# A change to a kernel

A Trainium2 kernel in raw Bass. Each change is traced through the code before it is run; then its result is given, and at the end why.

## The inputs

From the reference program:

~~~python
D_MODEL = 1024
BATCH = 1
SEQ = 256
DEPTH = 2
DEC_BATCH = 8
DEC_SEQ = 1
PAST_LEN = 2048
PAGE_SIZE = 128
HEAD_DIM = 64
D_A = 3 * D_MODEL // 8
D_B = D_MODEL // 4
D_C = D_MODEL - D_A - D_B
N_HEADS_B = D_B // HEAD_DIM
CONV_A = 3
CONV_C = 31
CHUNK = 128
D_IN = 3 * D_A + 2 * D_B + 2 * D_C
D_PLE = 256
D_FF = 11 * D_MODEL // 4
N_EXPERTS = 8
TOP_K = 2
D_EXPERT = 2 * D_MODEL
N_DENSE = (DEPTH + 1) // 2
N_MOE = DEPTH // 2
EPS = 1e-6
kernel_name = 'hybrid_conv_chunkmlp_conformer_decoder_step'
_drawn_inputs = setup_inputs
def setup_inputs(seed: int = 0) -> dict:
    key = jax.random.key(seed)
    ks = iter(jax.random.split(key, 40))
    f32 = jnp.float32
    def nrm(shape, scale):
        return jax.random.normal(next(ks), shape, f32) * scale
    def gain(shape):
        return 1.0 + nrm(shape, 0.05)
    return {
        'x_prompt': nrm((BATCH, SEQ, D_MODEL), 1.0),
        'x_sample': nrm((DEC_BATCH, DEC_SEQ, D_MODEL), 1.0),
        'state_conv_a': nrm((DEPTH, DEC_BATCH, CONV_A - 1, D_A), 1.0),
        'state_conv_c': nrm((DEPTH, DEC_BATCH, CONV_C - 1, D_C), 1.0),
        'p_prompt': nrm((DEPTH, BATCH, SEQ, D_PLE), 1.0),
        'p_sample': nrm((DEPTH, DEC_BATCH, DEC_SEQ, D_PLE), 1.0),
        'g_mix': gain((DEPTH, D_MODEL)),
        'w_in': nrm((DEPTH, D_MODEL, D_IN), D_MODEL ** -0.5),
        'w_conv_a': nrm((DEPTH, CONV_A, D_A), CONV_A ** -0.5),
        'w_s': nrm((DEPTH, N_HEADS_B, CHUNK, CHUNK), CHUNK ** -0.5),
        'b_s': 1.0 + nrm((DEPTH, N_HEADS_B, CHUNK), 0.1),
        'g_ln_b': gain((DEPTH, D_B)),
        'b_ln_b': nrm((DEPTH, D_B), 0.02),
        'w_conv_c': nrm((DEPTH, CONV_C, D_C), CONV_C ** -0.5),
        'b_conv_c': nrm((DEPTH, D_C), 0.02),
        'g_ln_c': gain((DEPTH, D_C)),
        'b_ln_c': nrm((DEPTH, D_C), 0.02),
        'g_out': gain((DEPTH, D_MODEL)),
        'w_o': nrm((DEPTH, D_MODEL, D_MODEL), D_MODEL ** -0.5),
        'g_ffn': gain((DEPTH, D_MODEL)),
        'w_ff_gate': nrm((N_DENSE, D_MODEL, D_FF), D_MODEL ** -0.5),
        'w_ff_up': nrm((N_DENSE, D_MODEL, D_FF), D_MODEL ** -0.5),
        'w_ff_down': nrm((N_DENSE, D_FF, D_MODEL), D_FF ** -0.5),
        'w_router': nrm((N_MOE, D_MODEL, N_EXPERTS), D_MODEL ** -0.5),
        'w_ex_gate': nrm((N_MOE, N_EXPERTS, D_MODEL, D_EXPERT), D_MODEL ** -0.5),
        'w_ex_up': nrm((N_MOE, N_EXPERTS, D_MODEL, D_EXPERT), D_MODEL ** -0.5),
        'w_ex_down': nrm((N_MOE, N_EXPERTS, D_EXPERT, D_MODEL), D_EXPERT ** -0.5),
        'g_ple': gain((DEPTH, D_MODEL)),
        'w_ple_gate': nrm((DEPTH, D_MODEL, D_MODEL), D_MODEL ** -0.5),
        'w_ple_proj': nrm((DEPTH, D_PLE, D_MODEL), D_PLE ** -0.5),
        'g_final': gain((D_MODEL,)),
    }
def setup_inputs(seed=0):
    import zlib
    import numpy as np
    out = dict(_drawn_inputs(seed))
    spreads = {}
    factors = {'b_ln_b': 2.878, 'b_ln_c': 2.879, 'g_ple': 5.619}
    for name, (base, spread) in spreads.items():
        noise = np.random.default_rng([zlib.crc32(name.encode()), seed]).standard_normal(out[name].shape)
        drawn = base * np.exp(spread * noise) if base else spread * noise
        out[name] = __import__('jax').numpy.asarray(drawn.astype(out[name].dtype))
    for name, factor in factors.items():
        out[name] = (out[name] * factor).astype(out[name].dtype)
    return out
~~~

## The kernel

This version passes the check below. Parts that the changes do not touch are left out, as marked.

~~~python
from contextlib import ExitStack, nullcontext
import concourse.bass as bass
from concourse import mybir
F32 = mybir.dt.float32
F32R = mybir.dt.float32r
I32 = mybir.dt.int32
ALU = mybir.AluOpType
ACT = mybir.ActivationFunctionType
AX_X = mybir.AxisListType.X
P = 128
D_MODEL, SEQ, DEPTH, NB = 1024, 256, 2, 8
HEAD = 64
D_A, D_B = 3 * D_MODEL // 8, D_MODEL // 4
D_C = D_MODEL - D_A - D_B
# ... lines 15 to 17 left out
T = SEQ + NB
KD = D_MODEL // P
CA, CB, CC = D_A // P, D_B // P, D_C // P
# ... lines 21 to 28 left out
WBLOCKS = 32
# ... lines 30 to 34 left out
QBLOCKS = 8
QUARTERS = WBLOCKS // QBLOCKS
SPLITS = 4
# ... lines 38 to 42 left out
KH = KF // 2
# ... lines 44 to 68 left out
N_ZC, N_ZAB = 2 * CC, 3 * CA + 2 * CB
BASE = []
_at = 0
for _l in range(DEPTH):
    _b = {}
# ... lines 74 to 76 left out
        _b[_name] = _at
        _at += _n
    BASE.append(_b)
BANKS = 4
_k = {"zc": KD, "zab": KD, "pp": KP, "wo": KD, "ff": KD, "down": KH, "ff2": KD, "down2": KH, "ple": KD}
NEED = []
_t = 0
for _b in BASE:
    _ends = sorted((v, n) for n, v in _b.items())
    for _i, (_v, _n) in enumerate(_ends):
        _stop = _ends[_i + 1][0] if _i + 1 < len(_ends) else _v + KD
        for _c in range(_v, _stop):
            _t += _k[_n]
            NEED.append(-(-_t // QBLOCKS))
DENSE_Q = PRE_MOE * QUARTERS
# ... lines 92 to 103 stand in the diff
    return min(k + 1 + AHEAD, TAIL_SLOTS * QUARTERS)
def build(nc, wstream, x_in, p_in, par_in, state_in, y_out, a_prompt, a_sample, c_prompt, c_sample, v_sample):
    xn_rows = nc.dram_tensor("xn_rows", [T, ROW], F32, kind="Internal").ap()
    y_rows = nc.dram_tensor("y_rows", [1 + UNITS * CAP, D_MODEL], F32, kind="Internal").ap()
    with ExitStack() as ctx:
        def sb(name, shape, dt=F32):
            return ctx.enter_context(nc.sbuf_tensor(name, shape, dt))
        def sem(name):
            return ctx.enter_context(nc.semaphore(name))
        ring = sb("ring", [P, RING, WBLOCKS * P])
        whi = sb("whi", [P, SPLITS, QBLOCKS * P], F32R)
        wlo = sb("wlo", [P, SPLITS, QBLOCKS * P], F32R)
        gh_hi, gh_lo = (sb(f"gh_{x}", [P, KD, T], F32R) for x in ("hi", "lo"))
        hid_hi, hid_lo = (sb(f"hid_{x}", [P, KH, T], F32R) for x in ("hi", "lo"))
        gz_tile = sb("gz", [P, KD - 2, T])
# ... lines 119 to 141 left out
        ones = {d: sb(f"ones_{d}", [P, P]) for d in (D_MODEL, D_A, D_B, 1)}
        before = sb("before", [P, P])
# ... lines 144 to 150 left out
        ycat = work[:, 0:KD * T].rearrange("p (c t) -> p c t", t=T)
# ... lines 152 to 161 left out
        gz = [gz_tile[:, k, :] for k in range(KD - 2)] + [small[:, k * T:(k + 1) * T] for k in range(2)]
# ... lines 163 to 178 left out
        first = cut(TT, N_EXP)
# ... lines 180 to 202 left out
            o = PAR[name][0] + i
            return par[:, l, o:o + 1]
        def cols(l, name):
# ... lines 206 to 212 stand in the diff
        first_quarter = sem("first_quarter_landed")
        landed = [sem(f"slot_landed_{i}") for i in range(RING)]
        tail_landed = sem("second_tail_slot_landed")
        dense = {n: sem(f"{n}_dense") for n in ("hi", "lo", "used")}
        tail = {n: sem(f"{n}_tail") for n in ("hi", "lo", "used")}
        acc_ready = sem("acc_ready")
        acc_evac = sem("acc_evacuated")
        dve_step = sem("dve_step")
        stored = sem("stored")
        flag_ready = sem("flag_ready")
# ... lines 223 to 233 stand in the diff
                                 "exp_in", "exp_out", "member", "ranks", "xn_stored", "row_ids",
                                 "cleared", "logits_t", "logits_copied", "roots_turned", "row_scales", "first_scales")}
        pair_landed = sem("pair_rows_landed")
        F.update({n: sem(n) for n in ("early_turned", "early_added", "spread", "last_y", "sums_turned", "h_added", "hi_ple")})
        M = {n: sem(f"{n}_moe") for n in (
            "hi", "lo", "used", "onehot", "indexed", "slot_tok", "rows_landed", "rows_turned", "xg_hi", "xg_lo",
            "gate", "up", "silu", "htok", "turned", "hexp_hi", "hexp_lo", "down", "y_tok", "y_stored", "y_free", "moves", "first_scale", "row_scale")}
        def quarter_at(q):
            return ring[:, q // QUARTERS % RING, q % QUARTERS * (QBLOCKS * P):(q % QUARTERS + 1) * (QBLOCKS * P)]
        block = ctx.enter_context(nc.Block())
        @block.sync
        def _(sp):
            for i in range(2):
                c = slice(i * KD // 2, (i + 1) * KD // 2)
                sp.dma_start(h[:, c, :], x_in[:, c, :]).then_inc(x_loaded[i], 16)
            def layer_inputs(l):
                sp.dma_start(sta[:, :, :, :], state_in[l, :, 0:NST_A].rearrange(
                    "p (c b k) -> p c b k", c=CA, b=NB)).then_inc(loaded[l], 16)
                sp.dma_start(stc[:, :, :, :], state_in[l, :, NST_A:NST_A + NST_C].rearrange(
                    "p (c b k) -> p c b k", c=CC, b=NB)).then_inc(loaded[l], 16)
                sp.dma_start(pe_in[:, :, :], p_in[l]).then_inc(loaded[l], 16)
            def load(slot, pos, landed=landed):
                sp.dma_start(ring[:, pos], wstream[bass.ds(slot, 1)].rearrange("s p n -> p (s n)")
                             if not isinstance(slot, int) else wstream[slot]).then_inc(
                                 landed[pos] if isinstance(landed, list) else landed, 16)
            sp.dma_start(par[:, 0, :], par_in[0]).then_inc(par_loaded[0], 16)
            n = QBLOCKS * P
            sp.dma_start(ring[:, 0, 0:n], wstream[0][:, 0:n]).then_inc(first_quarter, 16)
            sp.dma_start(ring[:, 0, n:], wstream[0][:, n:]).then_inc(landed[0], 16)
            layer_inputs(0)
            for s in range(1, RING):
                load(s, s)
            def wait_consumed(slot):
                qs = range(slot * QUARTERS, (slot + 1) * QUARTERS)
# ... lines 268 to 275 stand in the diff
                    load(s, s % RING)
            middle = PRE_MOE // 2
            dense_slots(RING, middle)
            sp.wait_ge(acc_ready, BASE[0]["pp"] + KD)
            sp.wait_ge(L[0]["glu"], 2 * CC)
            sp.dma_start(par[:, 1, :], par_in[1]).then_inc(par_loaded[1], 16)
            layer_inputs(1)
            dense_slots(middle, PRE_MOE)
            def unit_slots(e, base, js):
                for j in js:
                    sp.wait_ge(M["lo"], base * QUARTERS + QUARTERS * (j + 1 - RING))
                    load(e * UNIT_SLOTS + (PRE_MOE + j), j % RING)
            def tail_slots(slots_before):
                for j in range(TAIL_SLOTS):
                    sp.wait_ge(M["lo"], QUARTERS * (slots_before + j + 1 - RING))
# ... lines 291 to 294 left out
            sp.wait_ge(F["row_scales"], 1)
            for j in range(TT):
                sp.wait_ge(F["ntok"], 2 * TT)
                sp.dma_start(xn_rows[j * P:j * P + TOKS[j], :], ntok[j][0:TOKS[j], :]).then_inc(F["xn_stored"], 16)
# ... lines 299 to 301 left out
            sp.wait_ge(flag_ready, 1)
            some = sp.value_load(flag[0:1, 0:1], min_val=0, max_val=1)
            with sp.If(some > 0):
                for r in range(1, ROUNDS):
                    for j in range(RING):
                        sp.wait_ge(M["lo"], QUARTERS * (r * N_EXP * UNIT_SLOTS + j + 1 - RING))
                        load(PRE_MOE + j, j)
                    with sp.Fori(0, N_EXP - 1) as u:
# ... lines 310 to 312 left out
            with sp.If(some < 1):
                tail_slots(N_EXP * UNIT_SLOTS)
            for c in range(0, KD, 4):
                sp.wait_ge(F["y_fin"], min(c + 4, KD - Y_POOL))
                if c:
                    sp.wait_ge(y_pool, Y_POOL)
                sp.dma_start(y_out[:, c:c + 4, :], ycat[:, c:c + 4, :]).then_inc(y_out_stored, 16)
            sp.wait_ge(y_out_stored, 2 * 16)
# ... lines 321 to 327 stand in the diff
            pool.memset(before[:, :], 1.0).then_inc(consts, 1)
            pool.memset(lt8[:, :, :], 1.0).then_inc(consts, 1)
            pool.memset(apad[:, :, 0:TAPS_A - 1], 0.0).then_inc(consts, 1)
            pool.memset(cpad[:, :, 0:TAPS_C - 1], 0.0).then_inc(consts, 1)
            pool.iota(iota[:, :], [[1, CAP]], base=0, channel_multiplier=0,
                      allow_small_or_imprecise_dtypes=True).then_inc(consts, 1)
            pool.iota(slot_info[:, :, :, 0], [[P, TT], [0, UNITS + 1]], base=0, channel_multiplier=1,
# ... lines 335 to 349 stand in the diff
                                   pattern=[[0, NHEAD], [1, P]], channel_multiplier=-1).then_inc(S["w_sT"], 1)
# ... lines 351 to 358 stand in the diff
                pool.wait_ge(stored, 80 * (l + 1))
                pool.nop().then_inc(S["tails"], 1)
            pool.wait_ge(acc_ready, BASE[1]["wo"] + KD)
# ... lines 362 to 370 left out
            def move_rows(first, end):
                with pool.Fori(first, end) as u:
# ... lines 373 to 385 left out
            def sum_rows(ids, units, landed_before):
                for i in range(2):
                    if i:
                        pool.wait_ge(pair_landed, landed_before + 16 * TT)
                    for j in range(TT):
                        pool.indirect_dma_start(out=y_sum[j][0:TOKS[j], :], out_offset=None,
                                                in_=y_rows[0:1 + units * CAP, :],
                                                in_offset=bass.IndirectOffsetOnAxis(ap=ids[0:TOKS[j], i, j:j + 1], axis=0),
                                                compute_op=ALU.add if i else ALU.bypass).then_inc(pair_landed, 16)
# ... lines 395 to 413 left out
            for k in range(KD - Y_POOL, KD):
                pool.tensor_tensor(ycat[:, k, :], ycat[:, k, :], rstd[:, :], ALU.mult).then_inc(y_pool, 1)
            pool.wait_ge(stored, 16 * 5 * DEPTH)
# ... lines 417 to 468 left out
        def experts(pe, S, first, end):
# ... lines 470 to 511 left out
            with nullcontext(first) if last_unit else pe.Fori(first, end) as u:
                for q in range(UNIT_Q):
# ... lines 514 to 524 left out
                    pe.wait_ge(S["lo"], UNIT_Q * u + (q + 1))
# ... lines 526 to 555 left out
        def _(pe):
            at = [0]
            def block_of(S, q, w):
                return (whi[:, q % SPLITS, w * P:(w + 1) * P], wlo[:, q % SPLITS, w * P:(w + 1) * P])
            def project_fp32(first_chunk, n_chunks, rows, waits=None):
                for i in range(n_chunks):
                    c = first_chunk + i
                    if c >= BANKS:
                        pe.wait_ge(acc_evac, c - BANKS + 1)
                    for k in range(len(rows)):
                        q, w = divmod(at[0], QBLOCKS)
                        s = q // QUARTERS
                        assert in_fp32(q)
                        if at[0] == 0:
                            pe.wait_ge(first_quarter, 16)
                        elif at[0] % WBLOCKS == 0 or at[0] == QBLOCKS or (w == 0 and not in_fp32(q - 1)):
                            pe.wait_ge(landed[s % RING], 16 * (s // RING + 1))
                        if i == 0 and waits:
                            pe.wait_ge(waits, k + 1)
                        mm = pe.matmul(bank[c % BANKS][:, 0:T], quarter_at(q)[:, w * P:(w + 1) * P], rows[k],
# ... lines 576 to 582 stand in the diff
                        pe.wait_ge(acc_evac, c - BANKS + 1)
# ... lines 584 to 597 stand in the diff
                            mm.then_inc(S["used"], 1)
                        pe.matmul(out, wh, lo[k], start=False, stop=False)
                        mm = pe.matmul(out, wl, hi[k], start=False, stop=(k == len(hi) - 1))
                        at[0] += 1
                        if k == len(hi) - 1:
                            mm.then_inc(acc_ready, 1)
                        if after:
                            after(k)
            def average(out, d, srcs, signal, waits=None):
                for k, s in enumerate(srcs):
                    if waits:
                        pe.wait_ge(waits[0], waits[1] + k)
                    mm = pe.matmul(out[:, 0:T], ones[d][:, :], s, start=(k == 0), stop=(k == len(srcs) - 1))
                mm.then_inc(signal, 1)
            sums = [0]
            def average_of_sum(signal, ready, n=KD - 1):
                sums[0] += n - 1
                pe.wait_ge(sq_sum, sums[0])
                pe.matmul(bank[4][:, 0:T], ones[D_MODEL][:, :], sq[:, 0, :], start=True, stop=False)
                for k in range(n, KD):
                    pe.wait_ge(ready, k + 1)
                    mm = pe.matmul(bank[4][:, 0:T], ones[D_MODEL][:, :], sq[:, k, :], start=False, stop=(k == KD - 1))
                mm.then_inc(signal, 1)
            def both(a, b, n):
# ... lines 622 to 645 stand in the diff
                        mm = pe.transpose(bank[5][:, (t * CB + c) * P:(t * CB + c + 1) * P],
                                          lnb[:, c, t * P:(t + 1) * P], ident[:, :])
                mm.then_inc(S["vt"], 1)
                average_c = [cv[:, c, :] for c in range(CC)]
# ... lines 650 to 652 left out
                project_fp32(B["pp"], BANKS, [pe_in[:, k, :] for k in range(KP)])
                pe.wait_ge(S["vtok"], 1)
                pe.wait_ge(S["w_sT"], 1)
                wsT = cols(l, "w_sT").rearrange("p (h t) -> p h t", t=P)
# ... lines 657 to 663 left out
                average(bank[5], D_C, [sq[:, CA + CB + c, :] for c in range(CC)], S["variance"])
# ... lines 665 to 667 left out
                group_norm(0, D_A, range(CA))
                pe.wait_ge(S["root_v"], 2)
                group_norm(1, D_B, range(CA, CA + CB))
                project_fp32(B["pp"] + BANKS, KD - BANKS, [pe_in[:, k, :] for k in range(KP)])
                group_norm(2, D_C, range(CA + CB, KD))
                for k in range(KD):
# ... lines 674 to 680 stand in the diff
                    route_chunk(pe, KD - 1)
                    route(pe)
                if l:
                    average(bank[4], D_MODEL, [sq[:, k, :] for k in range(KD)], S["ms"], (S["sq_ffn"], 1))
                if l == 0:
                    hids = both(hid_hi, hid_lo, KH)
                    project(B["ff"], 1, *ghs, S["gh_ffn"])
                    average_of_sum(S["ms"], S["sq_ffn"])
                    project(B["ff"] + 1, KF - 1, *ghs)
                    project(B["down"], KD, *hids, S["hid"])
                    project(B["ff2"], KF, *ghs)
                    project(B["down2"], KD, *hids, S["hid2"])
# ... lines 693 to 718 left out
                else:
                    def square_mean(k):
                        pe.wait_ge(S["sq_ple"], k + 1)
# ... lines 722 to 729 left out
        def result_rows(act, u, half, y_ready=M["y_tok"]):
            act.wait_ge(M["down"], 2 * u + (half + 1))
            act.wait_ge(M["y_free"], u + 1)
            nc.scalar.activation(y_tok[:, half * 512:(half + 1) * 512], bank[6 + half][:, :],
                                 ACT.Copy, scale=out_scale).then_inc(y_ready, 1)
        def expert_functions(act, S, first, end):
            def high(u, q):
# ... lines 737 to 740 left out
                nc.scalar.activation(whi[:, q % SPLITS, :], quarter_at(q), ACT.Copy).then_inc(S["hi"], 1)
# ... lines 742 to 755 left out
            with nullcontext(first) if last_unit else act.Fori(first, end) as u:
                nc.scalar.activation(warm[:, 0:1], eps[:, :], ACT.Silu)
                for q in range(UNIT_Q):
                    n, r = divmod(q, GROUP_Q)
                    if r == 2 and 1 <= n <= NG:
                        act.wait_ge(S["turned"], NG * u + n)
                        nc.scalar.activation(hexp_hi[:, 4 * n - 4:4 * n, :].rearrange("p c t -> p (c t)"),
                                             bank[4][:, :], ACT.Copy).then_inc(S["hexp_hi"], 1)
# ... lines 764 to 766 left out
                    if q == 2:
# ... lines 768 to 771 left out
                        nc.scalar.activation(out_scale, x_rows[:, D_MODEL:ROW], ACT.Copy, scale=slot_gate[:, 0:1]).then_inc(
                            S["row_scale"], 1)
                    if r == 4 and n < NG:
# ... lines 775 to 779 left out
                        nc.scalar.activation(sg, bank[2 * (n % 2)][:, :], ACT.Silu, scale=row_scale).then_inc(
                            S["silu"], 1)
                    if last_unit and q == SPREAD_Q + 2:
                        act.wait_ge(F["early_turned"], 1)
                        nc.scalar.activation(spread, bank[5][:, 0:T], ACT.Copy).then_inc(F["spread"], 1)
# ... lines 785 to 793 left out
        def _(act):
# ... lines 795 to 798 left out
            def high_upto(n, S=dense):
                for i in range(done_hi[0], n):
                    q = SPLIT_Q[i] if S is dense else (PRE_MOE + N_EXP * UNIT_SLOTS) * QUARTERS + i
                    s = q // QUARTERS
                    if S is not dense and q % QUARTERS == 0:
                        act.wait_ge(tail_landed, 16)
                    if S is dense and (q % QUARTERS == 0 or in_fp32(q - 1)):
                        act.wait_ge(landed[s % RING], 16 * (s // RING + 1))
                    if i >= SPLITS:
# ... lines 808 to 813 stand in the diff
                act.wait_ge(acc_ready, chunk + 1)
                act.wait_ge(acc_evac, chunk)
                if k == 0:
                    act.wait_ge(L[l]["taps"], 1)
                nc.scalar.activation(pp[:, k, :], bank[chunk % BANKS][:, 0:T], ACT.Copy).then_inc(acc_evac, 1)
            def token_rows(j, half, b):
# ... lines 820 to 822 left out
                if j == CHUNKS:
                    act.wait_ge(F["cleared"], 2)
                nc.scalar.activation(ntok[j][0:TOKS[j], half * 512:(half + 1) * 512], bank[b][0:TOKS[j], :],
# ... lines 826 to 832 stand in the diff
                    act.wait_ge(x_loaded[k // 4], 16)
                nc.scalar.activation(sq[:, k, :], h[:, k, :], ACT.Square).then_inc(L[0]["sq_mix"], 1)
# ... lines 835 to 840 stand in the diff
                    nc.scalar.activation(sig[:, c % 2, :], pp[:, 2 * c + 1, :], ACT.Sigmoid).then_inc(S["sigmoid_zc"], 1)
                    if c == 0:
                        continue
                    if c == 1:
                        act.wait_ge(S["glu"], 2)
                for c in range(CB):
                    high_upto(dense_quarters(B["zab"] + c))
                    act.wait_ge(acc_evac, B["zab"] + c + 1)
                    nc.scalar.activation(zb[:, c, :], ycat[:, c, :], ACT.Gelu_apprx_tanh).then_inc(S["gelu"], 1)
                for c in range(CB, 2 * CB):
                    high_upto(dense_quarters(B["zab"] + c))
                    act.wait_ge(acc_evac, B["zab"] + c + 1)
                    nc.scalar.activation(zb[:, c, :], ycat[:, c, :], ACT.Gelu_apprx_tanh).then_inc(S["gelu"], 1)
# ... lines 854 to 858 left out
                for c in range(CB):
                    nc.scalar.activation(lnb[:, c, :], lnb[:, c, :], ACT.Identity, bias=col(l, "b_ln_b", c),
                                         scale=col(l, "g_ln_b", c)).then_inc(S["ln_b"], 1)
# ... lines 862 to 864 left out
                nc.scalar.activation(vtok[:, :, :].rearrange("p j d -> p (j d)"), bank[5][:, :], ACT.Copy).then_inc(
# ... lines 866 to 871 left out
                nc.scalar.activation(sq[:, CA + CB:KD, :], cv[:, :, :], ACT.Square).then_inc(S["squared"], 1)
                rows = (range(CA), range(CA, CA + CB), range(CA + CB, KD))
                def square_rows(g, ready):
                    act.wait_ge(*ready)
                    c = slice(rows[g][0], rows[g][-1] + 1)
                    nc.scalar.activation(sq[:, c, :], ycat[:, c, :], ACT.Square).then_inc(S["ys_sq"], 1)
# ... lines 878 to 884 left out
                for c in range(CC):
                    nc.scalar.activation(ycat[:, CA + CB + c, :], cv[:, c, :], ACT.Silu, bias=col(l, "b_ln_c", c),
                                         scale=col(l, "g_ln_c", c)).then_inc(S["y_c"], 1)
                square_rows(2, (S["y_c"], CC))
                nc.scalar.activation(warm[:, 0:1], eps[:, :], ACT.Sqrt)
                root_of(bank[6], root[:, :], (S["y_ms"], 3), S["y_root"])
                for k in range(BANKS, KD):
                    embedding_rows(l, k)
# ... lines 893 to 899 stand in the diff
                    if l and q >= 0:
                        if q == 0:
                            act.wait_ge(landed[0], 16 * (PRE_MOE // RING + 1))
                        act.wait_ge(dense["used"], len(SPLIT_Q) - SPLITS + q + 2)
                        nc.scalar.activation(whi[:, q, :], quarter_at(q), ACT.Copy).then_inc(M["hi"], 1)
                    act.wait_ge(acc_evac, B["wo"] + k + 1)
# ... lines 906 to 909 left out
                if l == 0:
                    root_of(bank[4], root[:, :], (S["ms"], 2), S["root"])
                    for half, (ff, down, hid) in enumerate((("ff", "down", "hid"), ("ff2", "down2", "hid2"))):
                        for f in range(KH):
# ... lines 914 to 923 left out
                            nc.scalar.activation(hid_hi[:, f, :], zb[:, 2 + n % 2, :], ACT.Copy).then_inc(S["hid_hi"], 1)
                        for k in range(KD):
                            high_upto(dense_quarters(B[down] + k))
                            if half:
                                act.wait_ge(acc_evac, B[down] + k + 1)
                                nc.scalar.activation(sq[:, k, :], h[:, k, :], ACT.Square).then_inc(S["sq_ple"], 1)
                else:
# ... lines 931 to 942 left out
                    act.wait_ge(M["hi"], N_EXP * UNIT_Q + AHEAD)
                    for half in range(2):
                        result_rows(act, N_EXP, half, F["last_y"])
                    with act.If(some > 0):
                        expert_functions(act, M, N_EXP, UNITS)
                        act.wait_ge(M["hi"], UNITS * UNIT_Q + AHEAD)
                        last_rows(act, UNITS)
                    for _ in range(AHEAD):
                        act.nop().then_inc(tail["hi"], 1)
                    done_hi[0] = AHEAD
                    for k in range(KD):
                        act.wait_ge(F["h_added"], k + 1)
                        nc.scalar.activation(gh_hi[:, k, :], h[:, k, :], ACT.Copy, scale=col(l, "g_ple", k)).then_inc(
                            F["hi_ple"], 1)
                        nc.scalar.activation(sq[:, k, :], h[:, k, :], ACT.Square).then_inc(S["sq_ple"], 1)
# ... lines 958 to 960 left out
                for k in range(KD):
# ... lines 962 to 965 left out
                    act.wait_ge(acc_evac, B["ple"] + k + 1)
                    nc.scalar.activation(sig[:, k % 2, :], up[:, k % 2, :], ACT.Sigmoid).then_inc(S["sig_ple"], 1)
# ... lines 968 to 1079 left out
        def expert_rows(dve, link, S, first, end):
# ... lines 1081 to 1085 left out
            def low(u, q):
                dve.wait_ge(S["hi"], UNIT_Q * u + (q + 1))
                v.tensor_tensor(wlo[:, q % SPLITS, :], quarter_at(q), whi[:, q % SPLITS, :].bitcast(F32),
                                ALU.subtract).then_inc(S["lo"], 1)
            def gathered_low(half):
                c = slice(half * 4, half * 4 + 4)
                v.tensor_tensor(xg_lo[:, c, :].rearrange("p c t -> p (c t)"), bank[XG_BANK[half]][:, :],
                                xg_hi[:, c, :].rearrange("p c t -> p (c t)").bitcast(F32),
                                ALU.subtract).then_inc(S["xg_lo"], 1)
# ... lines 1095 to 1112 left out
            with nullcontext(first) if last_unit else dve.Fori(first, end) as u:
                for q in range(UNIT_Q):
# ... lines 1115 to 1120 left out
                    elif r == 2 and 1 <= n <= NG:
                        c = slice(4 * n - 4, 4 * n)
                        dve.wait_ge(S["hexp_hi"], NG * u + n)
                        v.tensor_tensor(hexp_lo[:, c, :].rearrange("p c t -> p (c t)"), bank[4][:, :],
                                        hexp_hi[:, c, :].rearrange("p c t -> p (c t)").bitcast(F32),
                                        ALU.subtract).then_inc(S["hexp_lo"], 1)
# ... lines 1127 to 1131 left out
                    if last_unit:
                        if q == IDS_Q:
                            early_rows(link)
                        for half in range(2):
                            if q == EARLY_Q[half] + 1:
                                for b in range(4):
                                    k = half * 4 + b
                                    dve.wait_ge(F["early_turned"], k + 2)
                                    v.tensor_tensor(h[:, k, :], h[:, k, :], bank[b][:, 0:T], ALU.add).then_inc(
# ... lines 1141 to 1146 left out
        def _(dve):
# ... lines 1148 to 1154 left out
                ins.then_inc(dve_step, 1)
                return steps[0]
            done_lo = [0]
            def low_upto(n, S=dense):
# ... lines 1159 to 1164 stand in the diff
                done_lo[0] = max(done_lo[0], n)
            def gain(l, name, k, signal, hi=gh_hi, lo=gh_lo):
                link(nc.vector.tensor_scalar(hi[:, k, :], h[:, k, :], col(l, name, k), None, ALU.mult))
                nc.vector.scalar_tensor_tensor(lo[:, k, :], h[:, k, :], col(l, name, k), hi[:, k, :].bitcast(F32),
                                               ALU.mult, ALU.subtract).then_inc(signal, 1)
            sums = [0]
            def sum_square(ready, k):
                if 1 <= k < KD - 1:
# ... lines 1173 to 1176 left out
                    nc.vector.tensor_tensor(sq[:, 0, :], sq[:, 0, :], sq[:, k, :], ALU.add).then_inc(sq_sum, 1)
            def mix_gain(l, k):
                nc.vector.tensor_scalar(gz[k], h[:, k, :], col(l, "g_mix", k), None, ALU.mult).then_inc(L[l]["gh_mix"], 1)
# ... lines 1180 to 1182 left out
            def evacuate(chunk, dst, scale=rstd):
                if chunk < BASE[1]["ple"]:
                    low_upto(splits(NEED[chunk]))
                dve.wait_ge(acc_ready, chunk + 1)
                nc.vector.tensor_tensor(dst, bank[chunk % BANKS][:, 0:T], scale[:, :], ALU.mult).then_inc(acc_evac, 1)
            def add_to_h(chunk, k):
                low_upto(splits(NEED[chunk]))
# ... lines 1190 to 1196 stand in the diff
                    dve.wait_ge(x_loaded[k // 4], 16)
# ... lines 1198 to 1203 stand in the diff
                    dve.wait_ge(L[l - 1]["tails"], 1)
                nc.vector.tensor_copy(xa[:, :, :, 0:TAPS_A - 1], sta[:, :, :, :])
                link(nc.vector.tensor_copy(xc[:, :, :, 0:TAPS_C - 1], stc[:, :, :, :]))
# ... lines 1207 to 1241 left out
                def sample_taps():
# ... lines 1243 to 1252 left out
                    nc.vector.tensor_tensor(cv[:, :, SEQ:T], cv[:, :, SEQ:T], cols(l, "b_conv_c").unsqueeze(
                        2).to_broadcast([P, CC, NB]), ALU.add).then_inc(S["taps"], 1)
# ... lines 1255 to 1261 left out
                nc.vector.tensor_tensor(lnb[:, :, :], zb[:, 0:CB, :], bank[5][:, 0:T].unsqueeze(1).to_broadcast(
                    [P, CB, T]), ALU.subtract).then_inc(S["centred"], 1)
                wa = cols(l, "w_conv_a").rearrange("p (c k) -> p c k", k=TAPS_A)
                at = B["zab"] + 2 * CB
                dve.wait_ge(S["gelu"], 2 * CB)
                for c in range(CA):
# ... lines 1268 to 1272 left out
                    dve.wait_ge(acc_evac, at + 2 * c + 2)
# ... lines 1274 to 1284 left out
                def mix_a(c):
# ... lines 1286 to 1294 left out
                    dve.wait_ge(acc_evac, at + 2 * CA + c + 1)
# ... lines 1296 to 1306 left out
                nc.vector.tensor_tensor(cv[:, :, :], cv[:, :, :], bank[4][:, 0:T].unsqueeze(1).to_broadcast([P, CC, T]),
                                        ALU.subtract).then_inc(S["centred"], 1)
# ... lines 1309 to 1332 left out
                groups = ((range(CA), rstd2, sig[:, 0, :]), (range(CA, CA + CB), rstd, sig[:, 1, :]),
                          (range(CA + CB, KD), rstd2, root[:, :]))
                def normed_rows(g):
                    rows, dst, _ = groups[g]
                    for c in rows:
                        nc.vector.scalar_tensor_tensor(ycat[:, c, :], ycat[:, c, :], col(l, "g_out", c), dst[:, :],
# ... lines 1339 to 1341 left out
                    normed_rows(g)
                dve.wait_ge(S["y_normed"], CA)
                reciprocal_root((S["y_root"], 3), *groups[2][1:])
# ... lines 1345 to 1353 stand in the diff
                    if l and q >= 0:
                        dve.wait_ge(M["hi"], q + 1)
                        nc.vector.tensor_tensor(wlo[:, q, :], quarter_at(q), whi[:, q, :].bitcast(F32),
                                                ALU.subtract).then_inc(M["lo"], 1)
                    add_to_h(B["wo"] + k, k)
# ... lines 1359 to 1361 left out
                    else:
                        if k == KD - CB:
                            dve.wait_ge(S["tails"], 1)
# ... lines 1365 to 1369 left out
                if l == 0:
                    def hidden_low(n):
                        dve.wait_ge(S["hid_hi"], n + 1)
                        f = n % KH
                        nc.vector.tensor_tensor(hid_lo[:, f, :], zb[:, 2 + n % 2, :], hid_hi[:, f, :].bitcast(F32),
                                                ALU.subtract).then_inc(S["hid2" if n >= KH else "hid"], 1)
# ... lines 1376 to 1399 left out
                else:
# ... lines 1401 to 1405 left out
                    dve.wait_ge(M["lo"], N_EXP * UNIT_Q + AHEAD)
                    dve.wait_ge(F["early_added"], KD)
                    def sum_and_split(turned):
                        for _ in range(AHEAD):
                            dve.nop().then_inc(tail["lo"], 1)
                        def split(k):
                            dve.wait_ge(F["hi_ple"], k + 1)
                            nc.vector.scalar_tensor_tensor(gh_lo[:, k, :], h[:, k, :], col(l, "g_ple", k),
                                                           gh_hi[:, k, :].bitcast(F32), ALU.mult,
                                                           ALU.subtract).then_inc(S["gh_ple"], 1)
                        for k in range(KD):
                            dve.wait_ge(F["sums_turned"], turned + KD if turned else k + 1)
                            nc.vector.tensor_tensor(h[:, k, :], h[:, k, :], bank[LAST_BANKS[k]][:, 0:T],
                                                    ALU.add).then_inc(F["h_added"], 1)
# ... lines 1420 to 1424 left out
                    with dve.If(some > 0):
# ... lines 1426 to 1438 left out
                        dve.wait_ge(M["lo"], UNITS * UNIT_Q + AHEAD)
# ... lines 1440 to 1442 left out
                def gate_out(k):
                    if k >= 2:
                        dve.wait_ge(S["sig_ple"], k - 1)
                    evacuate(B["ple"] + k, up[:, k % 2, :])
                for k in range(KD):
# ... lines 1448 to 1456 left out
                    dve.wait_ge(S["sig_ple"], k + 1)
# ... lines 1458 to 1555 left out
~~~

## The check

Each version is built for the chip and then run in the instruction-level simulator with its race detector on. The run must end, and the outputs must be finite and agree with the reference within bounds. A version can fail by a data race, a semaphore race, a deadlock, NaN or inf, wrong values, a read of memory that it has not written, or a refusal by the build. The simulator fills memory that was never written with NaN and refuses most reads of bytes that still belong to an earlier tile. The race detector takes semaphore waits and drains, with what follows from them, as order. Queue order serves between TensorE's matmuls and transposes, except in the row-tile case below; on another engine it does not order a compute instruction's write after an earlier compute instruction's read, whatever the distance. It also counts as data races, when nothing orders them, two engines on one PSUM bank and 32-partition quadrant, reads included; two matmuls from different row tiles of one tiling mode into one bank and quadrant; and two Pool instructions in which different Q7 cores both read or both write the same 16 partitions, the cores being counted from each operand's start partition. A wait on an engine's compute instruction covers its earlier compute instructions. Most reads of SBUF or PSUM bytes last written under another tensor's name are refused, padding included.

## Change 1, to the kernel above

~~~diff
--- before.py
+++ after.py
@@ -92,12 +92,22 @@
 WO_FP32 = 3
 FP32_Q = [N_ZC + N_ZAB + KP * KD // QBLOCKS + WO_FP32] * DEPTH
 FP32_FROM = [NEED[_b["zc"]] - 1 for _b in BASE]
+SUM_FROM = 5
+SUM_Q = [NEED[_b["zab"] + _c] - 1 for _b in BASE for _c in range(SUM_FROM, N_ZAB)]
 def in_fp32(q):
-    return any(0 <= q - a < n for a, n in zip(FP32_FROM, FP32_Q))
+    return q not in SUM_Q and any(0 <= q - a < n for a, n in zip(FP32_FROM, FP32_Q))
 SPLIT_Q = [q for q in range(DENSE_Q) if not in_fp32(q)]
 SPLIT_AT = -len(SPLIT_Q) % SPLITS
 def splits(q):
     return sum(s < q for s in SPLIT_Q)
+def by_vector(q):
+    return sum(s < q for s in SPLIT_Q if s not in SUM_Q)
+def by_transfer(q):
+    return sum(s < q for s in SUM_Q)
+def place_of(q):
+    return (splits(q) + SPLIT_AT) % SPLITS
+def landings(q):
+    return 16 * sum(s <= q and place_of(s) == place_of(q) for s in SUM_Q)
 def dense_quarters(chunk):
     return splits(min(NEED[chunk] + AHEAD, DENSE_Q))
 def tail_quarters(k):
@@ -206,7 +216,6 @@
             o, n = PAR[name]
             return par[:, l, o:o + n]
         consts = sem("consts_ready")
-        ones_ready = sem("ones_ready")
         loaded = [sem(f"layer_inputs_loaded_{l}") for l in range(DEPTH)]
         par_loaded = [sem(f"parameters_loaded_{l}") for l in range(DEPTH)]
         x_loaded = [sem(f"x_loaded_{i}") for i in range(2)]
@@ -223,11 +232,14 @@
         sq_sum = sem("squares_summed")
         y_gained, y_pool, y_out_stored = (sem(n) for n in ("y_gained", "y_products_by_gpsimd", "y_out_stored"))
         late_step = sem("overflow_step")
+        minus_high = sem("minus_high_written")
+        low_landed = [sem(f"weights_added_to_minus_high_{i}") for i in range(SPLITS)]
+        rows_hi, rows_lo = sem("high_parts_of_rows"), sem("low_parts_of_rows")
         L = [{n: sem(f"{n}_{l}") for n in (
             "gh_mix", "sq_mix", "ms", "root", "sigmoid_zc", "glu", "gelu", "taps",
             "mean", "centred", "squared", "variance", "root_v", "scaled", "ln_b", "vt", "vtok", "mixed",
             "y_c", "y_a", "y_b", "ys_sq", "y_ms", "y_root", "y_normed", "sq_ffn",
-            "gh_ple", "sq_ple", "sig_ple", "tails", "w_sT", "y_hi", "y_lo")} for l in range(DEPTH)]
+            "gh_ple", "sq_ple", "sig_ple", "tails", "w_sT")} for l in range(DEPTH)]
         L[0].update({n: sem(n) for n in ("gh_ffn", "silu", "hid_f32", "hid_hi", "hid", "hid2")})
         L[1].update({n: sem(n) for n in ("y_fin_sq", "y_fin_h")})
         F = {n: sem(n) for n in ("ms_fin", "root_fin", "y_fin", "normed", "turned", "ntok", "logits",
@@ -268,8 +280,11 @@
                 whole = [q for q in qs if in_fp32(q)]
                 if whole:
                     sp.wait_ge(acc_ready, sum(n <= whole[-1] + 1 for n in NEED))
-                if len(whole) < QUARTERS:
-                    sp.wait_ge(dense["lo"], splits(qs.stop))
+                for q in qs:
+                    if q in SUM_Q:
+                        sp.wait_ge(low_landed[place_of(q)], landings(q))
+                if any(q not in SUM_Q and not in_fp32(q) for q in qs):
+                    sp.wait_ge(dense["lo"], by_vector(qs.stop))
             def dense_slots(first, end):
                 for s in range(first, end):
                     wait_consumed(s - RING)
@@ -321,7 +336,7 @@
         @block.gpsimd
         def _(pool):
             for d, t in ones.items():
-                pool.memset(t[:, :], 1.0 / d).then_inc(ones_ready, 1)
+                pool.memset(t[:, :], 1.0 / d).then_inc(consts, 1)
             pool.memset(eps[:, :], EPS).then_inc(consts, 1)
             pool.memset(scales[:, :], 1.0).then_inc(consts, 1)
             pool.memset(ident[:, :], 0.0).then_inc(consts, 1)
@@ -335,15 +350,25 @@
                       allow_small_or_imprecise_dtypes=True).then_inc(consts, 1)
             pool.iota(first_row, [[CAP, N_EXP]], base=1, channel_multiplier=0,
                       allow_small_or_imprecise_dtypes=True).then_inc(consts, 1)
-            pool.wait_ge(consts, 10)
+            pool.wait_ge(consts, 14)
             pool.affine_select(out=ident[:, :], in_=ident[:, :], compare_op=ALU.not_equal, fill=1.0,
                                base=0, pattern=[[-1, P]], channel_multiplier=1).then_inc(consts, 1)
             pool.affine_select(out=before[:, :], in_=before[:, :], compare_op=ALU.is_gt, fill=0.0,
                                base=0, pattern=[[1, P]], channel_multiplier=-1).then_inc(consts, 1)
             pool.affine_select(out=lt8[:, :, :], in_=lt8[:, :, :], compare_op=ALU.is_gt, fill=0.0,
                                base=0, pattern=[[1, N_EXP], [-1, N_EXP]], channel_multiplier=0).then_inc(consts, 1)
+            summed = [SUM_FROM]
+            def add_weights(l, end):
+                for c in range(summed[0], end):
+                    q = NEED[BASE[l]["zab"] + c] - 1
+                    at = place_of(q)
+                    pool.wait_ge(minus_high, by_transfer(q) + 1)
+                    pool.dma_start(wlo[:, at, :], quarter_at(q), accum_op=ALU.add).then_inc(low_landed[at], 16)
+                summed[0] = end
+            B_EARLY = 2 * CB + 4
             for l in range(DEPTH):
                 S = L[l]
+                summed[0] = SUM_FROM
                 pool.wait_ge(par_loaded[l], 16)
                 v = cols(l, "w_sT").rearrange("p (h t) -> p h t", t=P)
                 pool.affine_select(out=v, in_=v, compare_op=ALU.is_ge, fill=0.0, base=0,
@@ -351,8 +376,10 @@
                 pool.wait_ge(S["glu"], 2 * CC)
                 pool.dma_start(c_prompt[l], cpad[:, :, SEQ:SEQ + TAPS_C - 1]).then_inc(stored, 16)
                 pool.dma_start(c_sample[l], xc[:, :, :, :]).then_inc(stored, 16)
+                add_weights(l, B_EARLY)
                 pool.wait_ge(S["ln_b"], CB)
                 pool.dma_start(v_sample[l], lnb[:, :, SEQ:T]).then_inc(stored, 16)
+                add_weights(l, N_ZAB)
                 pool.wait_ge(S["y_a"], 1)
                 pool.dma_start(a_prompt[l], apad[:, :, SEQ:SEQ + TAPS_A - 1]).then_inc(stored, 16)
                 pool.dma_start(a_sample[l], xa[:, :, :, :]).then_inc(stored, 16)
@@ -576,7 +603,7 @@
                                        start=(k == 0), stop=(k == len(rows) - 1))
                         at[0] += 1
                     mm.then_inc(acc_ready, 1)
-            def project(first_chunk, n_chunks, hi, lo, waits=None, S=dense, after=None):
+            def project(first_chunk, n_chunks, hi, lo, waits=None, S=dense, after=None, waited=0):
                 for i in range(n_chunks):
                     c = first_chunk + i
                     if c >= BANKS:
@@ -584,14 +611,17 @@
                     out = bank[c % BANKS][:, 0:T]
                     for k in range(len(hi)):
                         q, w = divmod(at[0], QBLOCKS)
-                        if S is dense:
-                            q = splits(q)
-                        if w == 0:
-                            pe.wait_ge(S["lo"], q + 1)
-                        if S is dense:
-                            q += SPLIT_AT
+                        if S is not dense:
+                            if w == 0:
+                                pe.wait_ge(S["lo"], q + 1)
+                        else:
+                            if w == 0 and q in SUM_Q:
+                                pe.wait_ge(low_landed[place_of(q)], landings(q))
+                            elif w == 0:
+                                pe.wait_ge(S["lo"], by_vector(q) + 1)
+                            q = splits(q) + SPLIT_AT
                         if i == 0 and waits:
-                            pe.wait_ge(waits, k + 1)
+                            pe.wait_ge(waits, waited + k + 1)
                         wh, wl = block_of(S, q, w)
                         mm = pe.matmul(out, wh, hi[k], start=(k == 0), stop=False)
                         if w == 0:
@@ -622,24 +652,30 @@
                 return [a[:, k, :] for k in range(n)], [b[:, k, :] for k in range(n)]
             ghs = both(gh_hi, gh_lo, KD)
             mix = both(hid_hi, hid_lo, KD)
-            pe.wait_ge(ones_ready, len(ones))
+            pe.wait_ge(consts, len(ones))
             for _ in range(WARM_UP):
                 pe.matmul(bank[7][:, 0:P], ones[1][:, :], ones[1][:, :], start=True, stop=True)
-            pe.wait_ge(consts, 13)
+            pe.wait_ge(consts, 17)
             for l in range(DEPTH):
                 S, B = L[l], BASE[l]
+                def zab_chunks(first, n):
+                    for c in range(first, first + n):
+                        if c < SUM_FROM:
+                            project_fp32(B["zab"] + c, 1, gz)
+                        else:
+                            project(B["zab"] + c, 1, *ghs, rows_lo if c == SUM_FROM else None, waited=KD * 2 * l)
                 if l == 0:
                     average(bank[4], D_MODEL, [sq[:, k, :] for k in range(KD)], S["ms"], (S["sq_mix"], 1))
                 project_fp32(B["zc"], 1, gz, S["gh_mix"])
                 if l:
                     average_of_sum(S["ms"], S["sq_mix"], KD - 2)
                 project_fp32(B["zc"] + 1, N_ZC - 1, gz)
-                project_fp32(B["zab"], 2 * CB, gz)
+                zab_chunks(0, 2 * CB)
                 average(bank[5], D_B, [zb[:, c, :] for c in range(CB)], S["mean"], (S["gelu"], 1))
-                project_fp32(B["zab"] + 2 * CB, 2, gz)
+                zab_chunks(2 * CB, 2)
                 pe.wait_ge(S["squared"], 1)
                 average(bank[5], D_B, [sq[:, c, :] for c in range(CB)], S["variance"])
-                project_fp32(B["zab"] + 2 * CB + 2, 3 * CA - 2, gz)
+                zab_chunks(2 * CB + 2, 3 * CA - 2)
                 pe.wait_ge(S["ln_b"], CB)
                 for t in range(CHUNKS):
                     for c in range(CB):
@@ -674,7 +710,7 @@
                     if k < WO_FP32:
                         project_fp32(B["wo"] + k, 1, [ycat[:, c, :] for c in range(KD)], None if k else S["y_normed"])
                     else:
-                        project(B["wo"] + k, 1, *mix, S["y_lo"] if k == WO_FP32 else None)
+                        project(B["wo"] + k, 1, *mix, rows_lo if k == WO_FP32 else None, waited=KD * (2 * l + 1))
                     if l and k:
                         route_chunk(pe, k - 1)
                 if l:
@@ -808,6 +844,8 @@
                         act.wait_ge(S["used"], i - SPLITS + 2)
                     at = (i + SPLIT_AT if S is dense else i) % SPLITS
                     nc.scalar.activation(whi[:, at, :], quarter_at(q), ACT.Copy).then_inc(S["hi"], 1)
+                    if S is dense and q in SUM_Q:
+                        nc.scalar.activation(wlo[:, at, :], quarter_at(q), ACT.Copy, scale=-1.0).then_inc(minus_high, 1)
                 done_hi[0] = max(done_hi[0], n)
             def embedding_rows(l, k):
                 chunk = BASE[l]["pp"] + k
@@ -826,7 +864,7 @@
                                      ACT.Copy).then_inc(F["ntok"], 1)
             def final_rows(k):
                 nc.scalar.activation(ycat[:, k, :], h[:, k, :], ACT.Copy, scale=col(0, "g_final", k)).then_inc(y_gained, 1)
-            act.wait_ge(consts, 13)
+            act.wait_ge(consts, 17)
             nc.scalar.activation(warm[:, 0:1], eps[:, :], ACT.Sqrt)
             for k in range(KD):
                 if k % 4 == 0:
@@ -835,6 +873,11 @@
             for l in range(DEPTH):
                 S, B = L[l], BASE[l]
                 root_of(bank[4], root[:, :], (S["ms"], 1), S["root"])
+                act.wait_ge(S["gh_mix"], KD)
+                if l:
+                    act.wait_ge(acc_ready, BASE[0]["ple"] + KD)
+                for k in range(KD):
+                    nc.scalar.activation(gh_hi[:, k, :], gz[k], ACT.Copy).then_inc(rows_hi, 1)
                 for c in range(CC):
                     high_upto(dense_quarters(B["zc"] + 2 * c + 1))
                     act.wait_ge(acc_evac, B["zc"] + 2 * c + 2)
@@ -893,7 +936,7 @@
                 high_upto(dense_quarters(B["pp"] + KD - 1))
                 for k in range(KD):
                     act.wait_ge(S["y_normed"], k + 1)
-                    nc.scalar.activation(hid_hi[:, k, :], ycat[:, k, :], ACT.Copy).then_inc(S["y_hi"], 1)
+                    nc.scalar.activation(hid_hi[:, k, :], ycat[:, k, :], ACT.Copy).then_inc(rows_hi, 1)
                 for k in range(KD):
                     high_upto(dense_quarters(B["wo"] + k))
                     q = k - (KD - AHEAD)
@@ -1159,6 +1202,8 @@
                 for i in range(done_lo[0], n):
                     q = SPLIT_Q[i] if S is dense else (PRE_MOE + N_EXP * UNIT_SLOTS) * QUARTERS + i
                     at = (i + SPLIT_AT if S is dense else i) % SPLITS
+                    if S is dense and q in SUM_Q:
+                        continue
                     dve.wait_ge(S["hi"], i + 1)
                     nc.vector.tensor_tensor(wlo[:, at, :], quarter_at(q), whi[:, at, :].bitcast(F32),
                                             ALU.subtract).then_inc(S["lo"], 1)
@@ -1190,7 +1235,7 @@
                 dve.wait_ge(acc_ready, chunk + 1)
                 nc.vector.tensor_tensor(h[:, k, :], h[:, k, :], bank[chunk % BANKS][:, 0:T], ALU.add).then_inc(acc_evac, 1)
                 dve.wait_ge(acc_evac, chunk + 1)
-            dve.wait_ge(consts, 13)
+            dve.wait_ge(consts, 17)
             dve.wait_ge(par_loaded[0], 16)
             for k in range(KD):
                 if k % 4 == 0:
@@ -1198,6 +1243,10 @@
                 mix_gain(0, k)
             for l in range(DEPTH):
                 S, B = L[l], BASE[l]
+                for k in range(KD):
+                    dve.wait_ge(rows_hi, KD * 2 * l + k + 1)
+                    nc.vector.tensor_tensor(gh_lo[:, k, :], gz[k], gh_hi[:, k, :].bitcast(F32),
+                                            ALU.subtract).then_inc(rows_lo, 1)
                 dve.wait_ge(par_loaded[l], 16)
                 dve.wait_ge(loaded[l], 48)
                 if l:
@@ -1345,9 +1394,9 @@
                 dve.wait_ge(S["y_c"], CC)
                 normed_rows(2)
                 for k in range(KD):
-                    dve.wait_ge(S["y_hi"], k + 1)
+                    dve.wait_ge(rows_hi, KD * (2 * l + 1) + k + 1)
                     nc.vector.tensor_tensor(hid_lo[:, k, :], ycat[:, k, :], hid_hi[:, k, :].bitcast(F32),
-                                            ALU.subtract).then_inc(S["y_lo"], 1)
+                                            ALU.subtract).then_inc(rows_lo, 1)
                 dve.wait_ge(acc_evac, B["wo"])
                 for k in range(KD):
                     q = k - (KD - AHEAD)
~~~

### Trace

1. Hunks in order.
   - `SUM_Q` takes zab chunks 5 to 12 of both layers out of `in_fp32`; `by_vector`, `by_transfer`, `place_of` and `landings` are added.
   - `ones_ready` goes, and its increments join `consts`.
   - New semaphores are `minus_high`, `low_landed[4]`, `rows_hi` and `rows_lo`; `y_hi` and `y_lo` go.
   - SP waits on `low_landed`, and on `dense["lo"]` counted by `by_vector`.
   - Pool gains accumulating DMAs from `ring` into `wlo`, in two groups per layer.
   - PE gets `waited`, new waits and `zab_chunks`.
   - ACT writes `-high` into `wlo` and copies `gz` into `gh_hi`.
   - DVE skips `SUM_Q` and writes `gh_lo`.
   - Row counts change from per layer to cumulative.

2. `consts` counts. `ones` gives 4. The memsets of `eps, scales, ident, before, lt8, apad, cpad` give 7, and the three iotas give 3. That makes 14, matching `pool.wait_ge(consts, 14)`. Three affine selects make 17, matching the PE, ACT and DVE waits. Does `pe.wait_ge(consts, len(ones))` admit other increments? All come from Pool, where each core takes instructions in turn, so the first four completions are the `ones` memsets. The wait means what it says.

3. Quarter numbers. CA=3, CB=2, CC=3, KD=8, N_ZC=6, N_ZAB=13. With QBLOCKS=8, each zab chunk is one whole quarter. Layer 0: zc 0-5, zab 6-18, pp 19-20 (KP=2), wo 21-28. So `SUM_Q` is 11 to 18, and fp32 covers 0-23 minus these. D_FF=2816 gives 22 column blocks; taking KF=22 and KH=11, ff is 29-50, down 51-61, ff2 62-83, down2 84-94, ple 95-102. Layer 1 then starts at 103, with zab 109-121 and `SUM_Q` 114 to 121, and wo ends at 131. `SPLIT_Q` has 8+79+8+5 = 100 entries, so `SPLIT_AT` = 0. The KF line is left out, but the alignment w == 0 at zab starts agrees with these counts.

4. Places and landings. Layer 0 indices 0..7 sit at places 0,1,2,3,0,1,2,3. Layer 1 indices 87..94 sit at 3,0,1,2,3,0,1,2. `landings` gives 16,16,16,16,32,32,32,32, then 48 and 64 per place. Could two DMAs be in flight on one semaphore? The second at place 0 (i=4) needs `minus_high` 5, which follows ACT's `used >= 2`. That needs quarter 1's first matmul, which is behind quarter 0's PE wait for its landing. The Trainium skill's DMA page warns about sharing one semaphore between in-flight DMAs; here the first has fully landed before the second is issued.

5. Is `wlo` free when ACT writes `-high`? `act.wait_ge(S["used"], i - SPLITS + 2)` needs the first matmul of quarter i-3. TensorE matmuls complete in program order, so both `wl` and `wh` readers of quarter i-4 are done. An earlier DVE or DMA write there was awaited by PE. Pool then waits `minus_high >= by_transfer(q) + 1`, which also covers the preceding `whi` copy. PE waits for the landing before touching `whi` or `wlo`, so every link is ordered.

6. Is the accumulating DMA legal? The source is fp32 in SBUF and the destination float32r in SBUF. Accumulate and cast both belong to the GpSimd queue, and this is issued there. The shape is [128, 1024] on each side, one contiguous run per partition, with distinct elements. Old contents are -high, so the sum is weight minus high, the same quantity DVE produced. Whether the cast could round the source before adding, leaving zero, the Trainium skill does not say; it remains a numerical risk without a printed fault.

7. Ring reuse. Slot 2 is quarters 8-11: SP waits `acc_ready` 11 and place 0's 16. Slot 3 is all `SUM_Q`, with four landing waits. Slot 4 is 16, 17, 18 plus fp32 quarter 19, so SP waits 24's-type fp32 count through `NEED <= 20` and landings of 32. That phrase is loose: the fp32 count is 6+13+4 = 23 chunks. A landing covers ACT's two reads and the DMA's read of the quarter. For other split quarters, `by_vector(qs.stop)` counts exactly DVE's increments because `continue` skips only `SUM_Q`.

8. Landing waits by readers. ACT's first quarter 11 has `in_fp32(10)` true, so it waits for slot 2; 12 and 16 are slot starts. PE at 19 is fp32 with 18 not fp32, so its `not in_fp32(q - 1)` branch waits. Layer 1: 114 follows fp32 113, 116 and 120 are slot starts, and PE at 122 waits after 121. All are covered.

9. Row splits. ACT waits `gh_mix` KD before copying `gz`, and in layer 1 `acc_ready` through ple's last chunk, so layer 0's PE reads of `gh_hi` and `gh_lo` are over. DVE waits `rows_hi` 1..8 (17..24 in layer 1) and PE waits `rows_lo` likewise. The y rows take 9..16 and 25..32, matching `KD * (2 * l + 1) + k + 1`. Later `gain` writes to `gh` follow a wo chunk's `acc_ready`, after every zab matmul. The evacuation still multiplies by `rstd`, so the operand is unchanged. Aliases of `small` are left out, but writers formerly needing PE past zab 12 now still follow `rows_lo` through PE.

10. Does layer 1's start circle? PE's zc 0 waits `gh_mix`, not the split. `average_of_sum` gives `ms`, ACT takes the root, then waits ple (already consumed) and copies. DVE then splits and evacuates zc. No link returns to an earlier one.

11. Could the zab phase circle? Visible calls on ACT at zab 2 and 3, if AHEAD is 3, reach quarters 11 and 12. Quarters 13-18 need calls in left-out ACT lines. Pool adds chunks 5, 6, 7, then waits `ln_b`, then adds 8-12. `ln_b` needs `variance`, which PE issues after zab 5 and before zab 6. PE's own `ln_b` wait stands after zab 12. So a cycle could come, for instance, from DVE's scaling behind the evacuation of zab 8 or later, or from ACT's highs for 13 to 18 behind something needing them. The deciding lines are left out; the printed lines show no such link, and `B_EARLY = 2 * CB + 4` stops exactly at zab 7.

12. The handover to the experts: ACT's q-th prefetch waits `used >= 100 - 4 + q + 2`, so place q's last dense quarter 96+q is finished, and with AHEAD 3 the largest wait is 100, which is reached. `project` bumps `used` once per quarter, zab included, giving exactly 100.

13. Weighing. No printed line gives a race, an uncounted semaphore or a cycle. The riskiest new access is the accumulating DMA into `wlo`, closed by `pool.wait_ge(minus_high, by_transfer(q) + 1)` before it and `pe.wait_ge(low_landed[place_of(q)], landings(q))` after it. What remains is a deadlock in unseen ACT or DVE order, and cast behaviour. The forecast is that it should pass.

Verdict before the run: it passes the check (chance of passing: 70 in 100).

### Result

The version passed the check.

## Why change 1 passed

A near version failed with a semaphore race:

~~~text
SemaphoreRace: PE (I-1019) waits for semaphore $130 weights_added_to_minus_high >= 16, which can be met by Pool (I-670) (incremented it to 16) and also by Pool (I-672) (incremented it to 32): on hardware the wait may pass after either.
~~~

From that version to this one (the hunks that bear on the fault; 12 others are left out):

~~~diff
--- before.py
+++ after.py
@@ -105,4 +105,8 @@
 def by_transfer(q):
     return sum(s < q for s in SUM_Q)
+def place_of(q):
+    return (splits(q) + SPLIT_AT) % SPLITS
+def landings(q):
+    return 16 * sum(s <= q and place_of(s) == place_of(q) for s in SUM_Q)
 def dense_quarters(chunk):
     return splits(min(NEED[chunk] + AHEAD, DENSE_Q))
@@ -231,6 +234,6 @@
         late_step = sem("overflow_step")
         minus_high = sem("minus_high_written")
-        low_landed = sem("weights_added_to_minus_high")
-        z_hi, z_lo, y_hi, y_lo = (sem(n) for n in ("z_hi", "z_lo", "y_hi", "y_lo"))
+        low_landed = [sem(f"weights_added_to_minus_high_{i}") for i in range(SPLITS)]
+        rows_hi, rows_lo = sem("high_parts_of_rows"), sem("low_parts_of_rows")
         L = [{n: sem(f"{n}_{l}") for n in (
             "gh_mix", "sq_mix", "ms", "root", "sigmoid_zc", "glu", "gelu", "taps",
@@ -278,6 +281,7 @@
                 if whole:
                     sp.wait_ge(acc_ready, sum(n <= whole[-1] + 1 for n in NEED))
-                if any(q in SUM_Q for q in qs):
-                    sp.wait_ge(low_landed, 16 * by_transfer(qs.stop))
+                for q in qs:
+                    if q in SUM_Q:
+                        sp.wait_ge(low_landed[place_of(q)], landings(q))
                 if any(q not in SUM_Q and not in_fp32(q) for q in qs):
                     sp.wait_ge(dense["lo"], by_vector(qs.stop))
@@ -358,7 +362,7 @@
                 for c in range(summed[0], end):
                     q = NEED[BASE[l]["zab"] + c] - 1
-                    at = (splits(q) + SPLIT_AT) % SPLITS
+                    at = place_of(q)
                     pool.wait_ge(minus_high, by_transfer(q) + 1)
-                    pool.dma_start(wlo[:, at, :], quarter_at(q), accum_op=ALU.add).then_inc(low_landed, 16)
+                    pool.dma_start(wlo[:, at, :], quarter_at(q), accum_op=ALU.add).then_inc(low_landed[at], 16)
                 summed[0] = end
             B_EARLY = 2 * CB + 4
@@ -613,5 +617,5 @@
                         else:
                             if w == 0 and q in SUM_Q:
-                                pe.wait_ge(low_landed, 16 * (by_transfer(q) + 1))
+                                pe.wait_ge(low_landed[place_of(q)], landings(q))
                             elif w == 0:
                                 pe.wait_ge(S["lo"], by_vector(q) + 1)
~~~

The easiest place to break was the counting of the accumulating DMAs that Pool issues. In the near version all of them incremented one `low_landed`, and PE waited for `16 * (by_transfer(q) + 1)`. Its run was refused: PE's wait for 16 could be met by Pool I-670 or by I-672, because two transfers were in flight and nothing orders their completions. The Trainium skill's DMA page states the same rule: one semaphore per in-flight slot, since a later DMA's early engine completions can fill the count.

Here `low_landed` is a list over `SPLITS`, incremented as `low_landed[at]` and awaited as `low_landed[place_of(q)], landings(q)`. Two transfers on one semaphore target the same `wlo` place. The second is issued only after `pool.wait_ge(minus_high, by_transfer(q) + 1)`. That follows ACT's `act.wait_ge(S["used"], i - SPLITS + 2)`, which PE can satisfy only after its landing wait for the earlier transfer at that place. So each wait for 16, 32, 48 or 64 has one possible set of increments.

Merging `ones_ready` into `consts` and the z and y row semaphores into `rows_hi` and `rows_lo` is kept right by the totals 4, 14 and 17 and by the offsets `KD * 2 * l` and `KD * (2 * l + 1)`.

The trace in hindsight. Step 4 decided it: it asked whether two DMAs could be in flight on one semaphore and closed that through `used` and PE's landing wait.

Step 7 is loosely worded, but "the fp32 count is 6+13+4 = 23 chunks" is right. For slot 4, `whole[-1]` is 19, so the count is of `NEED <= 20`: 6 zc, 13 zab and 4 pp chunks do give 23, but "24's-type fp32 count" names no value in the code; the wait is for 23.

Step 11 rested on left-out ACT and DVE lines, and step 3 took `KF` as 22 from `D_FF`, the `KF` line being left out. Step 6 left the accumulate's cast open. The pass settles the cycle for the simulator, and shows that whatever the cast does there keeps the outputs within the check's bounds; neither was run on a chip.

To carry over. When DMAs signal a consumer through a counted semaphore and it waits for one of them rather than for the total of all issued on it, check that a second DMA on that semaphore cannot be issued until the wait for the first has passed or the first has landed in full; otherwise give each in-flight slot its own semaphore.
